# A change to a kernel

A Trainium2 kernel in Tile. Each change is traced through the code before it is run; then its result is given, and at the end why.

## The inputs

From the reference program:

~~~python
D_MODEL = 1024
BATCH = 1
SEQ = 512
DEPTH = 2
GRID_W = 64
CTX_LEN = 256
N_MIXERS = 3
EPS = 1e-6
POOL_WINDOWS = (2, 4, 8, 16)
POOL_GROUPS = 4
POOL_GW = D_MODEL // POOL_GROUPS
HEAD_DIM = 128
N_HEADS = D_MODEL // HEAD_DIM
N_KV_HEADS = N_HEADS // 2
QKV_WIDTH = (N_HEADS + 2 * N_KV_HEADS) * HEAD_DIM
ROPE_BASE = 10000.0
Q_BLOCK = 128
CHUNK = 128
GMLP_HALF = 2 * D_MODEL
GMLP_GROUPS = 8
GMLP_GW = GMLP_HALF // GMLP_GROUPS
D_FF = 4 * D_MODEL
kernel_name = "hybrid_pool_gqa_gmlp_dit_block"
_drawn_inputs = setup_inputs
def setup_inputs(seed: int = 0) -> dict:
    key = jax.random.key(seed)
    ks = jax.random.split(key, 24)
    f32 = jnp.float32
    D = D_MODEL
    nP, nA, nG = n_layers_of(0), n_layers_of(1), n_layers_of(2)
    def nrm(k, shape, s):
        return jax.random.normal(k, shape, f32) * s
    return {
        "x": nrm(ks[0], (BATCH, SEQ, D), 1.0),
        "c": nrm(ks[1], (BATCH, D), 1.0),
        "ctx": nrm(ks[2], (BATCH, CTX_LEN, D), 1.0),
        "c_ctx": nrm(ks[3], (D,), 1.0),
        "ada_w": nrm(ks[4], (DEPTH, D, 6 * D), 0.5 * D ** -0.5),
        "ada_b": nrm(ks[5], (DEPTH, 6 * D), 0.02),
        "norm_g": 1.0 + nrm(ks[6], (DEPTH, 2, D), 0.02),
        "mlp_w1": nrm(ks[7], (DEPTH, D, D_FF), D ** -0.5),
        "mlp_w2": nrm(ks[8], (DEPTH, D_FF, D), D_FF ** -0.5),
        "pool_w": nrm(ks[9], (nP, POOL_GROUPS, POOL_GW, POOL_GW), POOL_GW ** -0.5),
        "pool_scale": 1.0 + nrm(ks[10], (nP, D), 0.02),
        "attn_w_qkv": nrm(ks[11], (nA, D, QKV_WIDTH), D ** -0.5),
        "attn_w_o": nrm(ks[12], (nA, N_HEADS * HEAD_DIM, D), (N_HEADS * HEAD_DIM) ** -0.5),
        "attn_q_g": 1.0 + nrm(ks[13], (nA, HEAD_DIM), 0.02),
        "attn_k_g": 1.0 + nrm(ks[14], (nA, HEAD_DIM), 0.02),
        "gm_w_in": nrm(ks[15], (nG, D, 2 * GMLP_HALF), D ** -0.5),
        "gm_ln_g": 1.0 + nrm(ks[16], (nG, GMLP_HALF), 0.02),
        "gm_ln_b": nrm(ks[17], (nG, GMLP_HALF), 0.02),
        "gm_ws": nrm(ks[18], (nG, GMLP_GROUPS, CHUNK, CHUNK), CHUNK ** -0.5),
        "gm_bs": nrm(ks[19], (nG, GMLP_GROUPS, CHUNK), 0.02),
        "gm_w_out": nrm(ks[20], (nG, GMLP_HALF, D), GMLP_HALF ** -0.5),
        "final_g": 1.0 + nrm(ks[21], (D,), 0.02),
    }
def setup_inputs(seed=0):
    import zlib
    import numpy as np
    out = dict(_drawn_inputs(seed))
    spreads = {}
    factors = {'ctx': 5.938,
     'norm_g': 4.136,
     'pool_scale': 8.0,
     'attn_q_g': 26.809,
     'attn_k_g': 28.134,
     'final_g': 7.471}
    for name, (base, spread) in spreads.items():
        noise = np.random.default_rng([zlib.crc32(name.encode()), seed]).standard_normal(out[name].shape)
        drawn = base * np.exp(spread * noise) if base else spread * noise
        out[name] = __import__('jax').numpy.asarray(drawn.astype(out[name].dtype))
    for name, factor in factors.items():
        out[name] = (out[name] * factor).astype(out[name].dtype)
    return out
~~~

## The kernel

This version passes the check below. Parts that the changes do not touch are left out, as marked.

~~~python
import math
from contextlib import ExitStack
import concourse.bass as bass
import concourse.tile as tile
from concourse import mybir
from concourse._compat import with_exitstack
F32 = mybir.dt.float32
F32R = mybir.dt.float32r
AF = mybir.ActivationFunctionType
ALU = mybir.AluOpType
AX = mybir.AxisListType
P = 128
D = 1024
KT = D // P
SEQ = 512
CTX = 256
T = SEQ + CTX
FF = 4096
CH = 256
NCH = FF // CH
HD = 128
NH = 8
NKV = 4
EPS = 1e-6
WINDOWS = (2, 4, 8, 16)
PAD = 8
PADW = PAD + SEQ + PAD + CTX + PAD
LAT0 = PAD
CTX0 = PAD + SEQ + PAD
GRID_W = 64
PASSES = ((0, 0), (0, 1), (1, 0))
CG = 4
ADA_1 = (0, 2, 4, 5, 6, 1, 7, 3, 8, 9, 10, 11)
STRASSEN_FROM = (5, 4)
BEHIND = 600
@with_exitstack
def dit_block_kernel(ctx: ExitStack, tc: tile.TileContext, xT, cols, adab, adaw, w1, w2, wqkv, wo,
                     poolw, gvec, rope, edge, eye, out):
    nc = tc.nc
    act, dve, pool, pe = nc.scalar, nc.vector, nc.gpsimd, nc.tensor
    def sb(stack, name, bufs):
        return stack.enter_context(tc.tile_pool(name=name, bufs=bufs))
    const = sb(ctx, "const", 1)
    big = sb(ctx, "big", 1)
    wp = sb(ctx, "wp", 4)
    ap_ = sb(ctx, "ap", 2)
    rp = sb(ctx, "rp", 2)
    sc = sb(ctx, "sc", 4)
    sm = sb(ctx, "sm", 4)
    mc = sb(ctx, "mc", 5)
    raws = sb(ctx, "raws", 2)
    mm, aux = (ctx.enter_context(tc.tile_pool(name=n, bufs=b, space=bass.MemoryType.PSUM))
               for n, b in (("mm", 2), ("aux", 4)))
    scope = ExitStack()
    praws = sb(scope, "praws", 7)
    pp = sb(scope, "pp", 1)
    accp, rbp = (mc, "mc"), (rp, "r")
    uid = [0]
    def new(p, shape, dt, tag, bufs=None):
        uid[0] += 1
        kw = {"bufs": bufs} if bufs else {}
        return p.tile(shape, dt, tag=tag, name=f"{tag}{uid[0]}", **kw)
    def ps_mm():
        return new(mm, [P, 1024], F32, "mm")
    def ps_aux():
        return new(aux, [P, 512], F32, "aux")
    def hilo(hi, lo, src, lo_eng=dve):
        act.activation(hi, src, AF.Copy)
        lo_eng.tensor_tensor(lo, src, hi.bitcast(F32), op=ALU.subtract)
    ident = const.tile([P, P], F32, tag="ident", name="ident")
    nc.sync.dma_start(ident, eye)
    pcol = const.tile([P, 8, KT], F32, tag="pcol", name="pcol")
    nc.sync.dma_start(pcol, cols)
    h_lat = big.tile([P, KT, SEQ], F32, tag="h_lat", name="h_lat")
    h_ctx = big.tile([P, KT, CTX], F32, tag="h_ctx", name="h_ctx")
    praw = (praws, [P, 1024], F32, "praw")
    ada_acc = ada_r = None
    edges = pp.tile([P, 4, 2, PAD], F32, tag="edges", name="edges")
    nc.sync.dma_start(edges, edge)
    for k in range(0, KT, 2):
        nc.sync.dma_start(h_lat[:, k : k + 2], xT[:, k : k + 2, :SEQ])
        nc.sync.dma_start(h_ctx[:, k : k + 2], xT[:, k : k + 2, SEQ:])
    bcol = pp.tile([P, 2, 48], F32, tag="bcol", name="bcol")
    nc.sync.dma_start(bcol, adab)
# ... lines 85 to 88 left out
    pw = pp.tile([P, KT, 256], F32, tag="pw", name="pw")
# ... lines 90 to 95 left out
    ones_r = const.tile([P, P], F32R, tag="ones", name="ones")
# ... lines 97 to 100 left out
    neghalf = const.tile([P, 8], F32, tag="neghalf", name="neghalf")
    pool.memset(neghalf, -0.5)
    mod = [const.tile([P, 48, 2], F32, tag=f"mod{i}", name=f"mod{i}") for i in range(2)]
    dve.tensor_copy(mod[1], bcol[:, 1].unsqueeze(2).to_broadcast([P, 48, 2]))
    am = [[const.tile([P, KT, 2], F32, tag=f"am{i}{j}", name=f"am{i}{j}") for j in range(2)] for i in range(2)]
    gp = const.tile([P, KT, 2], F32, tag="gp", name="gp")
    s_f = const.tile([P, KT, 2], F32, tag="s_f", name="s_f")
# ... lines 108 to 115 left out
    dve.tensor_copy(s_w[:, :, :2], s_f)
    def load_w(src, lo_eng=dve, ring=None, raw=None):
        t = new(wp, [P, 2, 1024], F32R, "w")
        if raw is None:
            raw = new(*(ring or (raws, [P, 1024], F32, "raw")))
            nc.sync.dma_start(raw, src)
        hilo(t[:, 0], t[:, 1], raw, lo_eng)
        return t
    def a_scale(i, j, k0, k1):
        ns = 1 if i and j else 2
        g = pcol[:, 2 * i + j, k0:k1].unsqueeze(2).to_broadcast([P, k1 - k0, ns])
        s = (1 + 3 * j) * 8
        dve.scalar_tensor_tensor(am[i][j][:, k0:k1, :ns], mod[i][:, s + k0 : s + k1, :ns], 1.0, g, op0=ALU.add, op1=ALU.mult)
    def ada_done(i, b):
        k0 = 4 * (b % 2)
        if b // 2 in (1, 4):
            a_scale(i, b // 2 // 3, k0, k0 + 4)
        if i == 0 and b // 2 == 2:
            g = pcol[:, 4, k0 : k0 + 4].unsqueeze(2).to_broadcast([P, 4, 2])
            dve.tensor_tensor(gp[:, k0 : k0 + 4], mod[0][:, 16 + k0 : 20 + k0], g, op=ALU.mult)
    def ada0_block(b):
        ada0_done(b, ada0_products(b))
    def ada0_products(b):
        ps = ps_aux()
# ... lines 140 to 159 left out
    def ada0_done(b, row):
        pt = ps_aux()
        for c in range(4):
            pe.transpose(pt[:, c * P : c * P + P], row[:, c * P : c * P + P], ident)
        tmp = new(sm, [P, 4, 2], F32, "sm8")
        sums = pt.rearrange("p (c j s) -> p c s j", c=4, j=CG)[:, :, :2]
        dve.tensor_reduce(tmp, sums, axis=AX.X, op=ALU.add)
        bias = bcol[:, 0, 4 * b : 4 * b + 4].unsqueeze(2).to_broadcast([P, 4, 2])
        dve.tensor_tensor(mod[0][:, 4 * b : 4 * b + 4], tmp, bias, op=ALU.add)
        ada_done(0, b)
# ... lines 170 to 203 left out
    def hs(k0, k1, c0, n):
        if c0 < SEQ:
            return h_lat[:, k0:k1, c0 : c0 + n]
        return h_ctx[:, k0:k1, c0 - SEQ : c0 - SEQ + n]
    def new_m(name, ctx_too=True):
        parts = [[big.tile([P, KT, SEQ], F32R, tag=t, name=f"{name}_{t}") for t in ("m_hi", "m_lo")]]
        if ctx_too:
            parts.append([[mc.tile([P, 4, CTX], F32R, tag="mc", name=f"{name}_c{x}{i}") for i in range(2)] for x in range(2)])
        return parts
    def ms(m, x, k, c0, n):
        if c0 < SEQ:
            return m[0][x][:, k, c0 : c0 + n]
        k0, k = (k.start // 4, slice(k.start % 4, (k.stop - 1) % 4 + 1)) if isinstance(k, slice) else (k // 4, k % 4)
        return m[1][x][k0][:, k, c0 - SEQ : c0 - SEQ + n]
    def squares(acc, k, w, c0, n, place=None):
        if acc is None:
            acc = new(accp[0], [P, w, n], F32, accp[1]) if place is None else place
            act.activation(acc, hs(k, k + w, c0, n), AF.Square)
        else:
            sq = new(sc, [P, w, n], F32, "sc")
            act.activation(sq, hs(k, k + w, c0, n), AF.Square)
            dve.tensor_tensor(acc, acc, sq, op=ALU.add)
        return acc
    def all_squares(c0, n, place=None, k1=KT):
        acc, w = None, 512 // n if place is None else place.shape[1]
        for k in range(0, k1, w):
            acc = squares(acc, k, w, c0, n, place)
        return acc
    def rstd_cols(n, accs, ps):
        m = n // P
        sums = [acc[:, j] for acc in accs for j in range(acc.shape[1])]
        for i in range(m):
            for j, x in enumerate(sums):
                pe.matmul(ps[:, i : i + 1], x[:, i * P : i * P + P], ones[:, :1], start=j == 0, stop=j == len(sums) - 1)
        var = new(sm, [P, m], F32, "sm8")
        dve.tensor_scalar(var, ps[:, :m], 1.0 / D, EPS, op0=ALU.mult, op1=ALU.add)
        rr = new(sm, [P, m], F32, "sm8")
        pool.tensor_tensor(rr, var, neghalf[:, :m], op=ALU.pow)
        return rr
    def spread_rstd(n, accs, bank=None):
        ps, o = (ps_aux(), 256) if bank else (ps_mm(), 512)
        rr = rstd_cols(n, accs, ps)
        return spread(rr, n, ps[:, o : o + n])
    def spread(rr, n, ps):
        for i in range(n // P):
            pe.matmul(ps[:, i * P : i * P + P], rr[:, i : i + 1].to_broadcast([P, P]), ident, start=True, stop=True)
        return ps
    def rstd(c0, n, acc=None, place=None, bank=None):
        ps = spread_rstd(n, [all_squares(c0, n) if acc is None else acc], bank)
        rb = new(rbp[0], [P, n], F32, rbp[1]) if place is None else place
        act.activation(rb, ps, AF.Copy)
        return rb
    def modulated(i, j, ranges, m, both=True):
        for k in range(0, KT, 2):
            for c0, n, rb in ranges:
# ... lines 259 to 270 left out
            yield
    def norm_steps(i, j, c0, n, m, acc=None, place=None, bank=None):
        rb = rstd(c0, n, acc, place, bank)
        yield
        yield from modulated(i, j, [(c0, n, rb)], m)
    def step(steps):
        while steps:
            try:
                next(steps[0])
                return
            except StopIteration:
                steps.pop(0)
    def run(*steps):
        steps = list(steps)
        while steps:
            step(steps)
    def add_gated(dt, ps, gate, c0, n):
        s = 0 if c0 < SEQ else 1
        h = hs(dt, dt + 1, c0, n)[:, 0]
        dve.scalar_tensor_tensor(h, ps, gate[:, dt, s : s + 1], h, op0=ALU.mult, op1=ALU.add)
    def blocks_of(ranges):
        for c0, n in ranges:
            while n > 0:
                k = min(n, 512 - c0 % 512)
                yield c0, k
                c0, n = c0 + k, n - k
# ... lines 297 to 299 left out
        for _ in range(0, len(ws), 1024 // n):
# ... lines 301 to 312 left out
    def m1_done(outs, pss):
        for a, ps in zip(outs, pss):
            n = ps.shape[1]
            r = new(rp, [P, T], F32, "r")[:, :n]
            act.activation(r, ps, AF.Relu)
            hi = a[:, 0, :n]
            act.activation(hi, r, AF.Square)
            act.activation(r, r, AF.Square)
            dve.tensor_tensor(a[:, 1, :n], r, hi.bitcast(F32), op=ALU.subtract)
    def strassen_inputs(m, xs, tmp, cuts):
        def quarter(i, j):
            return [m[0][x][:, 4 * i : 4 * i + 4, 256 * j : 256 * j + 256] for x in range(2)]
        def total(dst, a, b, op):
            s, e = (new(tmp[0], [P, 4, 256], F32, tmp[1]) for _ in range(2))
            with tc.high_priority(offset=-BEHIND):
                for o, x in ((s, 0), (e, 1)):
                    dve.tensor_tensor(o, a[x].bitcast(F32), b[x].bitcast(F32), op=op)
                dve.tensor_tensor(s, s, e, op=ALU.add)
                hilo(dst[0], dst[1], s)
# ... lines 332 to 335 left out
        def steps(todo):
            for x in todo:
                total(*x)
                yield
        return (b22, b12, b21, b11, b7, b6, b1), [steps(sums[i:j]) for i, j in zip((0,) + cuts, cuts + (5,))]
    def m1_strassen(raw, inputs, a, op, m=None):
        op, eng = op(), pool if m else dve
        a11, a12, a21, a22 = (raw[:, i, 512 * j : 512 * j + 512] for i in range(2) for j in range(2))
        ps, px, py = ps_mm(), ps_aux(), ps_aux()
# ... lines 345 to 370 left out
        act.activation(t, q[:, 0::3], AF.Copy)
        c, d = (new(rp, [P, T], F32, "r")[:, :512].rearrange("p (q n) -> p q n", q=2) for _ in range(2))
        dve.tensor_tensor(c, q[:, 1:3], t, op=ALU.subtract)
        for i in range(2):
            dve.tensor_tensor(d[:, i], q[:, 2 - i], t[:, i], op=ALU.add)
        dve.tensor_tensor(d, d, px.rearrange("p (q n) -> p q n", q=2), op=ALU.add)
        dve.tensor_tensor(d, d, py[:, :256].unsqueeze(1).to_broadcast([P, 2, 256]), op=ALU.add)
        blocks = a.rearrange("p t x (b n) -> p (t x b) n", n=256)
        todo = [(c, c, 1, 5), (d, d, 0, 7)]
        if m:
            pc = ps_aux()
            for t, ws in enumerate(((got[1], got[7]), (got[8], got[2]))):
                for k in range(KT):
                    for wx in range(2):
                        for ax in range(2 - wx):
                            pe.matmul(pc[:, t * 256 : t * 256 + 256], ws[k // 4][:, wx, k % 4 * P : k % 4 * P + P],
                                      ms(m, ax, k, SEQ, CTX), start=k + wx + ax == 0, stop=k == KT - 1 and wx == 1)
            todo.append((new(sc, [P, 2, 256], F32, "sc"), pc.rearrange("p (q n) -> p q n", q=2), 2, 6))
        for r, src, o, stride in todo:
            hi, lo = (blocks[:, o + x : o + x + stride + 1 : stride] for x in (0, 3))
            act.activation(r, src, AF.Relu)
            act.activation(hi, r, AF.Square)
            act.activation(r, r, AF.Square)
            dve.tensor_tensor(lo, r, hi.bitcast(F32), op=ALU.subtract)
    beside = []
    def m2_chunk(ws, a, gate, ranges, side=None, start=(), at=6, each=None):
        blocks = list(blocks_of(ranges))
        for dt in range(KT):
# ... lines 399 to 404 left out
            if dt % 4 < 2:
                ps = ps_mm()
                places = [ps[:, c0 % SEQ + i * SEQ : c0 % SEQ + i * SEQ + n] for i, (c0, n) in enumerate(blocks)]
            else:
                places = [ps_aux()[:, :n] for _, n in blocks]
            for t in range(2):
                for wx in range(2):
                    lhs = ws[t][:, wx, dt * P : dt * P + P]
                    for ax in range(2 - wx):
                        for ps, (c0, n) in zip(places, blocks):
                            pe.matmul(ps, lhs, a[:, t, ax, c0 : c0 + n], start=t + wx + ax == 0,
                                      stop=t == 1 and wx == 1)
            for ps, (c0, n) in zip(places, blocks):
                add_gated(dt, ps, gate, c0, n)
            if each:
                each(dt)
    def mlp(i, m, total, last, first=None, between=None, ahead=None, strassen=None, acts=(), ws=()):
        gate = mod[i][:, 40:48]
        prev, acts, sides = None, list(acts), []
        for c in range(NCH):
            w2s = ()
            if prev is not None and 5 <= c < NCH - 1:
                w2s = [load_w(w2[i, 2 * c - 2 + t]) for t in range(2)]
            if not acts:
                several = 2 if first and c == 0 else 1
                acts = [new(ap_, [P, 2, 2, T], F32R, "act") for _ in range(several)]
                if strassen and c > 1 and c >= strassen[0]:
                    raw = strassen[2]()
                    for t in range(2):
                        nc.sync.dma_start(raw[:, t], w1[i, 2 * c + t])
                    m1_strassen(raw, inputs, acts[0], strassen[3], m if total > SEQ else None)
                    ws = ()
                else:
                    ws = ws or [load_w(w1[i, 2 * c + t]) for t in range(2 * several)]
                outs = [a[:, t] for a in acts for t in range(2)]
                if not ws:
                    pass
                elif several > 1:
                    m1_chunk(ws, outs, m, first)
                else:
                    for t in range(2):
                        m1_chunk(ws[t : t + 1], outs[t : t + 1], m, [[(0, total)]])
                ws = ()
            a = acts.pop(0)
            if between:
                between(c)
# ... lines 451 to 455 left out
            if prev is not None:
                side = [sides.pop(0)] if sides else []
                m2_chunk(w2s or [load_w(w2[i, 2 * c - 2 + t]) for t in range(2)], prev, gate, [(0, total)], side)
                run(*side)
            prev = a
        wa, wb = ([load_w(w2[i, 2 * c + t]) for t in range(2)] for c in (NCH - 2, NCH - 1))
        (rng, each, after), rest = last[0], last[1:]
        m2_chunk(wa, prev, gate, [rng])
        m2_chunk(wb, a, gate, [rng], each=each)
        side = []
        m2_chunk(wa, prev, gate, [(rest[0][0][0], sum(r[1] for r, _, _ in rest))], side, [after], 2)
        if ahead:
            ahead()
        after = ()
        for n, (rng, each, then) in enumerate(rest):
            m2_chunk(wb, a, gate, [rng], side, after, each=each)
            after = [then]
        run(*side)
        return after
    bands = pp.tile([P, 4, 3, P + 2 * PAD], F32, tag="bands", name="bands")
    steps = [pp.tile([P, P + 4 * PAD], F32, tag=f"step{i}", name=f"step{i}") for i in range(3)]
    for z in (0, P + 2 * PAD):
        pool.memset(steps[0][:, z : z + 2 * PAD], 0.0)
    dve.tensor_copy(steps[0][:, 2 * PAD : 2 * PAD + P], ident)
    cur, lo_, hi_ = steps[0], 0, P + 4 * PAD
    for g, win in enumerate(WINDOWS):
# ... lines 482 to 486 left out
        for e in range(3):
            todo = [(bands[:, g, e, 1:], cur[:, PAD + 1 : 3 * PAD + P], PAD + 1)]
            if e:
                o = PAD if e == 1 else P
                v = new(sm, [P, PAD], F32, "sm8")
                dve.tensor_tensor(v, cur[:, PAD + o : 2 * PAD + o], edges[:, g, e - 1], op=ALU.mult)
                todo.append((bands[:, g, e, o : o + PAD], v, PAD + o))
            for dst, src, o in todo:
                dve.scalar_tensor_tensor(dst, src, 1.0 / win, steps[0][:, o : o + dst.shape[1]], op0=ALU.mult, op1=ALU.subtract)
    segs = ((0, 0, SEQ), (1, SEQ, CTX))
    by_hand = ExitStack()
    by_hand.enter_context(tc.manual_schedule(engines={mybir.EngineType.PE}))
    turned = [big.tile([P, 4, D], F32, tag=t, name=f"turned_{t}") for t in ("m_hi", "m_lo")]
    accs = [None, None]
    for k in range(0, KT, 2):
        for s, c0, n in segs:
            ps = ps_aux() if s else ps_mm()
            for i in range(n // P):
                for kk in range(2):
                    pe.transpose(ps[:, i * 256 + kk * P : i * 256 + kk * P + P], hs(k + kk, k + kk + 1, c0 + i * P, P)[:, 0], ident)
            dst, src = turned[s][:, : n // P, k * P : k * P + 256], ps.rearrange("p (i c) -> p i c", c=256)
            if s:
                dve.tensor_copy(dst, src)
                accs[s] = squares(accs[s], k, 2, c0, n)
            else:
                act.activation(dst, src, AF.Copy)
                for kk in range(2):
                    accs[s] = squares(accs[s], k + kk, 1, c0, n)
    for s, c0, n in segs:
        rr = rstd_cols(n, [accs[s]], ps_aux())
        for i in range(n // P):
            t = turned[s][:, i]
            if i % 2:
                act.activation(t, t, AF.Copy, scale=rr[:, i : i + 1])
            else:
                dve.tensor_scalar(t, t, rr[:, i : i + 1], None, op0=ALU.mult)
    pooled = [new(ap_, [P, 2, 2, T], F32, "act").rearrange("p a b n -> p (a b) n") for _ in range(2)]
    def pool_tile(k):
        g, ps = k // 2, ps_mm()
        w = WINDOWS[g] // 2
        for s, c0, n in segs:
            for i in range(n // P):
                e = 1 if i == 0 else 2 if i == n // P - 1 else 0
                a = PAD if e == 1 else PAD + 1 - w
                b = PAD + P if e == 2 else PAD + P + w
                o = c0 + i * P - PAD
                pe.matmul(ps[:, o + a : o + b], turned[s][:, i, k * P : k * P + P], bands[:, g, e, a:b],
                          start=i == 0, stop=i == n // P - 1, skip_group_check=True)
        dst = pooled[k // 4][:, k % 4]
        if k % 2:
            act.activation(dst, ps[:, :T], AF.Copy)
        else:
            dve.tensor_copy(dst, ps[:, :T])
    aw = [new(wp, [P, KT, 256], F32, "w") for _ in range(2)]
    def scaled_weights(k0, k1):
        for k in range(k0, k1):
            act.activation(aw[0][:, k], pw[:, k], AF.Copy, scale=am[0][0][:, k, 0:1])
            dve.tensor_scalar(aw[1][:, k], pw[:, k], am[0][0][:, k, 1:2], None, op0=ALU.mult)
    accs = [None, None]
    def mix(dt):
        ps = ps_mm()
        for s, c0, n in segs:
            for kc in range(2):
                k = dt // 2 * 2 + kc
                pe.matmul(ps[:, c0 : c0 + n], aw[s][:, k, dt % 2 * P : dt % 2 * P + P], pooled[k // 4][:, k % 4, c0 : c0 + n],
                          start=kc == 0, stop=kc == 1)
        return ps
    tails = []
    def mixed(dt, ps):
        for s, c0, n in segs:
            add_gated(dt, ps[:, c0 : c0 + n], gp, c0, n)
            if dt < KT - 1:
                accs[s] = squares(accs[s], dt, 1, c0, n)
            else:
                tails.append(new(sc, [P, 1, n], F32, "sc"))
                act.activation(tails[s], hs(dt, dt + 1, c0, n), AF.Square)
    row = ada0_products(2)
# ... lines 564 to 568 left out
    for b, tag in ((6, "m_hi"), (8, "m_lo")):
        landing[b] = big.tile([P, 4, D], F32, tag=tag, name=f"block{b}")
    for dt in range(8):
# ... lines 572 to 574 left out
        if dt == KT - 1:
            ws = [load_w(w1[0, t]) for t in range(2)]
        ps = mix(dt)
        if dt % 2 == 0:
            ada0_done(b, row)
            if b == 3:
                scaled_weights(4, 8)
        mixed(dt, ps)
    row = ada0_products(8)
    by_hand.enter_context(tc.manual_schedule(engines={mybir.EngineType.DVE, mybir.EngineType.Activation}))
    stats = ps_aux()
    rrs = [rstd_cols(n, [accs[s], tails[s]], stats[:, 4 * s : 4 * s + n // P]) for s, _, n in segs]
    ada0_done(8, row)
    row = ada0_products(7)
    rbs = [spread(rrs[s], n, ps_aux()[:, :n]) for s, _, n in segs]
    m = new_m("m")
    units = [u for k in range(0, KT, 2) for u in ((0, k, 1), (0, k + 1, 1), (1, k, 2))]
    act0 = new(ap_, [P, 2, 2, T], F32R, "act")
    pss = [ps_mm()[:, :T] for _ in range(2)]
    held = {}
    def normed(u):
        s, k, w = units[u]
        _, c0, n = segs[s]
        t = held[u] = new(sc, [P, w, n], F32, "sc")
        if s:
            dve.tensor_tensor(t, hs(k, k + w, c0, n), rbs[s].unsqueeze(1).to_broadcast([P, w, n]), op=ALU.mult)
        else:
            dve.scalar_tensor_tensor(t[:, 0], hs(k, k + 1, c0, n)[:, 0], am[0][1][:, k, :1], rbs[s], op0=ALU.mult, op1=ALU.mult)
    def moved(u):
        s, k, w = units[u]
        _, c0, n = segs[s]
        t, hi = held[u], ms(m, 0, slice(k, k + w), c0, n)
        if s:
            for x in range(w):
                act.activation(t[:, x], t[:, x], AF.Identity, scale=am[0][1][:, k + x, 1:2], bias=mod[0][:, 24 + k + x, 1:2])
            act.activation(hi, t, AF.Copy)
        else:
            act.activation(hi, t, AF.Identity, bias=mod[0][:, 24 + k, :1])
    def used(u):
        s, k0, w = units[u]
        _, c0, n = segs[s]
        k = slice(k0, k0 + w)
        t, hi, lo = held.pop(u), ms(m, 0, k, c0, n).bitcast(F32), ms(m, 1, k, c0, n)
        if s:
            dve.tensor_tensor(lo, t, hi, op=ALU.subtract)
        else:
            dve.scalar_tensor_tensor(lo, t, mod[0][:, 24 + k0, :1], hi, op0=ALU.add, op1=ALU.subtract)
        for k in range(k0, k0 + w):
            for wt, ps in zip(ws, pss):
                for wx in range(2):
                    for ax in range(2 - wx):
                        pe.matmul(ps[:, c0 : c0 + n], wt[:, wx, k * P : k * P + P], ms(m, ax, k, c0, n),
                                  start=k + wx + ax == 0, stop=k == KT - 1 and wx == 1)
    for u in range(len(units) + 2):
        if u < len(units):
# ... lines 630 to 634 left out
        if u == 1:
            last = ada0_products(9)
            ada0_done(7, row)
        elif u == 3:
            ada0_done(9, last)
    ws = [load_w(w1[0, 2 + t]) for t in range(2)]
    by_hand.close()
    m1_done([act0[:, t] for t in range(2)], pss)
    def rest_of_shift():
        rest = s_w[:, :, :2]
        dve.tensor_tensor(rest, mod[0][:, :KT], mod[0][:, :KT], op=ALU.subtract)
        ps = ps_aux()
        for kc in range(2):
            for g in range(4):
                o = g * (P // CG)
                pe.matmul(ps[o : o + P // CG, :256], s_w[:, 2 * g + kc], pw[:, 2 * g + kc], start=kc == 0, stop=kc == 1)
        row = new(sc, [P, 256], F32, "sc")
        act.activation(row, ps[:, :256], AF.Copy)
        pt = ps_aux()
        for d in range(2):
            pe.transpose(pt[:, d * P : d * P + P], row[:, d * P : d * P + P], ident)
        left = new(sm, [P, 4, 2, 2], F32, "sm16", 2)
        dve.tensor_tensor(left, pt[:, :256].rearrange("p (d g s) -> p g d s", d=2, g=4)[:, :, :, :2],
# ... lines 658 to 662 left out
    def between0(c):
        if c == 0:
            ada0_block(10)
            ada0_block(11)
        if c == 1:
            ada0_block(0)
            ada0_block(1)
            rest_of_shift()
        if 2 <= c < 14:
            beside.append(ada1_block(ADA_1[c - 2]))
            step(beside)
    parts = {}
    def lazy_m(name, ctx_too):
        if name not in parts:
            parts[name] = new_m(name, ctx_too)
        return parts[name]
    spot = {}
    def to_attn(c0, n):
        def place():
            if c0 not in spot:
                if c0 == SEQ:
                    spot[c0] = new(mc, [P, 2, 2, n], F32, "mc")
                else:
                    t = new(ap_, [P, 4, 2, n], F32, "act")
                    spot[0], spot[256] = t[:, :2], t[:, 2:]
            return spot[c0]
        def each(dt):
            if dt % 2:
                squares(place()[:, 0] if dt > 1 else None, dt - 1, 2, c0, n, place()[:, 0])
        def after():
            yield from norm_steps(1, 0, c0, n, lazy_m("a", True), place()[:, 0], place()[:, 1, 0])
        return (c0, n), each, after()
    last = [to_attn(SEQ, CTX), to_attn(0, 256), to_attn(256, 256)]
    kws = []
    def strassen0(m):
        nonlocal scope, praw, ada_acc, ada_r
        scope.close()
        scope = ExitStack()
        xsp, opp, rawp = sb(scope, "xs", 1), sb(scope, "op", 3), sb(scope, "pair", 1)
        xs = [xsp.tile([P, 2, 4, 256], F32R, tag=f"xs{i}", name=f"xs0{i}") for i in range(3)]
        praw = (raws, [P, 1024], F32, "raw")
        ada_acc = new(mc, [P, 2, 512], F32, "mc")
        ada_r = [xsp.tile([P, 512], F32R, tag=f"ada{x}", name=f"ada{x}") for x in range(2)]
        def op():
            got = {}
            def tile_of(n):
                for key, pair in (("a", (1, 2)), ("b", (7, 8))):
                    if n in pair:
                        if key not in got:
                            got[key] = new(wp, [P, 2, 2, 512], F32R, "w")
                        return got[key][:, n - pair[0]]
                return new(opp, [P, 2, 512], F32R, "op")
            return tile_of
        return STRASSEN_FROM[0], strassen_inputs(m, xs, (opp, "op"), (0, 1, 3)), lambda: new(rawp, [P, 2, 1024], F32, "pair"), op
    norm = mlp(0, m, T, last, between=between0, strassen=strassen0, acts=[act0], ws=ws, ahead=lambda: kws.extend(load_w(wqkv[u]) for u in range(2)))
    am_ = lazy_m("a", True)
    scope.close()
    scope = ExitStack()
    kvp = sb(scope, "kvp", 1)
    accp = rbp = (mc, "mc")
    kk = kvp.tile([P, 2, NKV, T], F32R, tag="k", name="k")
    v = kvp.tile([P, 2, 6, NKV * HD], F32R, tag="v", name="v")
    tabs = big.tile([P, 4, 4, HD], F32, tag="h_ctx", name="tabs")
    scale = HD ** -0.5
    def project(ws, ps, width, tt):
        for k in range(KT):
            u, o = k * width // 1024, k * width % 1024
            for ax in range(2):
                lhs = ms(am_, ax, k, tt * P, P)
                for wx in range(2 - ax):
                    pe.matmul(ps, lhs, ws[u][:, wx, o : o + width], start=k + ax + wx == 0, stop=k == KT - 1 and ax == 1)
    def inv_rms(x, n):
        sq = new(sc, [P, n, HD], F32, "sc")
        ss = new(sm, [P, n], F32, "sm8")
        for i in range(n):
            act.activation(sq[:, i], x[:, i], AF.Square, accum_out=ss[:, i : i + 1])
        dve.tensor_scalar(ss, ss, 1.0 / HD, EPS, op0=ALU.mult, op1=ALU.add)
        rr = new(sm, [P, n], F32, "rr", 4)
        pool.tensor_tensor(rr, ss, neghalf[:, :n], op=ALU.pow)
        return rr
    def rotated(ps, kind, t0, t, h):
        x = new(sc, [P, t, h, HD], F32, "sc")
        y = new(sc, [P, t, h, HD], F32, "sc")
        cos, sin = (tabs[:, 2 * kind + i, t0 : t0 + t] for i in range(2))
        p = ps.rearrange("p (t h c) -> p t h c", t=t, h=h)
        dve.tensor_tensor(x, p, cos.unsqueeze(2).to_broadcast([P, t, h, HD]), op=ALU.mult)
        for i, o in ((0, 64), (64, 0)):
            dve.tensor_tensor(y[:, :, :, i : i + 64], p[:, :, :, o : o + 64],
                              sin[:, :, i : i + 64].unsqueeze(2).to_broadcast([P, t, h, 64]), op=ALU.mult)
        dve.tensor_tensor(x, x, y, op=ALU.add)
        return x
    def k_tile(ws, tt):
        ps = ps_aux()
        project(ws, ps, NKV * HD, tt)
        yield
        ph = ps.rearrange("p (h c) -> p h c", h=NKV)
        rr = inv_rms(ph, NKV)
        if tt < SEQ // P:
            x = rotated(ps, 1, tt, 1, NKV)[:, 0]
        else:
            x = new(sc, [P, NKV, HD], F32, "sc")
            dve.tensor_tensor(x, ph, gk.unsqueeze(1).to_broadcast([P, NKV, HD]), op=ALU.mult)
        dve.tensor_tensor(x, x, rr.unsqueeze(2).to_broadcast([P, NKV, HD]), op=ALU.mult)
        yield
        pt = ps_aux()
        for h in range(NKV):
            pe.transpose(pt[:, h * P : h * P + P], x[:, h], ident)
        hi, lo = (kk[:, i, :, tt * P : tt * P + P] for i in range(2))
        hilo(hi, lo, pt.rearrange("p (h t) -> p h t", h=NKV))
    def v_tile(ws, tt):
        ps = ps_aux()
        project(ws, ps, NKV * HD, tt)
        hilo(v[:, 0, tt], v[:, 1, tt], ps)
    def q_steps(ws, half, key):
        ps = ps_aux()
        for t in range(2):
            project(ws, ps[:, t * 256 : t * 256 + 256], 256, 2 * half + t)
            yield
        rr = inv_rms(ps.rearrange("p (n c) -> p n c", n=4), 4)
        sr = new(sm, [P, 2, 4], F32, "sr", 4)
        pool.tensor_scalar(sr[:, 0], rr, scale, None, op0=ALU.mult)
        pool.tensor_scalar(sr[:, 1], rr, -scale, None, op0=ALU.mult)
        x = rotated(ps, 0, 2 * half, 2, 2)
        yield
        pt = ps_aux()
        for h in range(2):
            for t in range(2):
                pe.transpose(pt[:, h * 256 + t * P : h * 256 + t * P + P], x[:, t, h], ident)
        q = new(mc, [P, 2, 2, 256], F32R, "mc")
        hilo(q[:, 0], q[:, 1], pt.rearrange("p (h t) -> p h t", h=2))
        qs[key] = (q, sr)
    def scores(g, half, i, st):
        j, qq = i // 2, i % 2
        q, sr = qs[g, half]
        c = 2 * qq + j
        ps = ps_mm()
        for n, (qx, kx) in enumerate(PASSES):
            lhs = q[:, qx, j, qq * P : qq * P + P]
            pe.matmul(ps[:, :SEQ], lhs, kk[:, kx, g, :SEQ], start=n == 0, stop=n == 2)
            pe.matmul(ps[:, SEQ:T], lhs, kk[:, kx, g, SEQ:], start=n == 0, stop=n == 2)
        mx = new(sm, [P, 1], F32, "mx")
        dve.tensor_reduce(mx, ps[:, :T], axis=AX.X, op=ALU.max)
        nb = new(sm, [P, 1], F32, "nb")
        dve.tensor_tensor(nb, mx, sr[:, 1, c : c + 1], op=ALU.mult)
        pr = new(rp, [P, T], F32, "r")
        rs = new(sm, [P, 1], F32, "rs")
        act.activation(pr, ps[:, :T], AF.Exp, scale=sr[:, 0, c : c + 1], bias=nb, accum_out=rs)
        ri = new(sm, [P, 1], F32, "ri")
        dve.reciprocal(ri, rs)
        dve.tensor_scalar(pr, pr, ri, None, op0=ALU.mult)
        st[i] = pr
    def turn(i, st):
        if i % 2 == 0:
            st["pT", i // 2] = new(ap_, [P, 2, 6, 256], F32R, "act")
        pT, pr, qq = st["pT", i // 2], st.pop(i), i % 2
        for b in range(2):
            pt = ps_aux()
            for k in range(3):
                o = (3 * b + k) * P
                pe.transpose(pt[:, k * P : k * P + P], pr[:, o : o + P], ident)
            hi, lo = (pT[:, x, 3 * b : 3 * b + 3, qq * P : qq * P + P] for x in range(2))
            hilo(hi, lo, pt[:, : 3 * P].rearrange("p (k q) -> p k q", k=3))
    def values(g, j, st):
        if j == 0:
            st["o"] = new(mc, [P, 2, 2, 256], F32R, "mc")
        o, pT = st["o"], st.pop(("pT", j))
        po = ps_aux()
        for px in range(2):
            for k in range(6):
                for vx in range(2 - px):
                    pe.matmul(po[:, :256], v[:, vx, k, g * HD : g * HD + HD], pT[:, px, k],
                              start=k + vx + px == 0, stop=k == 5 and px == 1)
        hilo(o[:, 0, j], o[:, 1, j], po[:, :256])
    def out_steps(half, o, ws, after):
        c0 = half * 256
        for dt in range(KT):
            ps = ps_aux()
            for ax in range(2):
                for j in range(2):
                    for wx in range(2 - ax):
                        pe.matmul(ps[:, :256], ws[j][:, wx, dt * P : dt * P + P], o[:, ax, j],
                                  start=j + wx + ax == 0, stop=j == 1 and ax == 1)
            add_gated(dt, ps[:, :256], mod[1][:, 16:24], c0, 256)
            if dt % 3 == 2:
                yield
        if after:
            yield
            yield from after(c0, 256)
    def to_mlp(c0, n):
        return norm_steps(1, 1, c0, n, lazy_m("m2", False), bank=c0 > 0)
    TILES = (4, 5, 0, 1, 2, 3)
    ws = kws + [load_w(wqkv[u]) for u in range(2, 4)]
    angles = new(raws, [P, 2, 4, HD], F32, "raw")
    nc.sync.dma_start(angles, rope)
    grow = new(raws, [P, 4, HD], F32, "raw")
    nc.sync.dma_start(grow, gvec)
    gk = const.tile([P, HD], F32, tag="gk", name="gk")
    nc.sync.dma_start(gk, gvec[:, 2])
    for x in (2, 3, 0, 1):
        dve.tensor_tensor(tabs[:, x], angles[:, x % 2], grow[:, x].unsqueeze(1).to_broadcast([P, 4, HD]), op=ALU.mult)
    def q_fill(g, ws):
        return [q_steps(ws, half, (g, half)) for half in range(2)]
    qs = {}
    ks = [k_tile(ws, tt) for tt in TILES]
# ... lines 867 to 869 left out
            run(ks[n - 2])
        next(x)
        for _ in range(1 + 2 * (n > 0)):
            step(norm)
    run(ks[4])
    prev = ks[5]
    fill = q_fill(0, [load_w(wqkv[8 + u]) for u in range(2)])
    ws = []
    for n in range(2):
        next(fill[n])
        next(fill[n])
        run(prev)
        next(fill[n])
        prev = fill[n]
        ws.extend(load_w(wqkv[4 + 2 * n + u]) for u in range(2))
    st, late, pend, wos = {}, [], [], None
    for n, tt in enumerate(TILES):
        v_tile(ws, tt)
        run(prev)
        if n in (2, 4):
            scores(0, 0, n // 2 - 1, st)
    fill = []
    for n in range(8 * NKV):
        g, half, i = n // 8, n // 4 % 2, n % 4
        if i == 0 and half == 0 and g + 1 < NKV:
            fill = q_fill(g + 1, [load_w(wqkv[8 + 2 * (g + 1) + u], pool) for u in range(2)])
        if 0 < n < 8 * NKV - 1:
            scores((n + 1) // 8, (n + 1) // 4 % 2, (n + 1) % 4, st)
        if i < 2 or g == NKV - 1:
            step(late)
            step(late)
        elif i == 2:
            step(fill[:1])
            step(fill[:1])
        if i == 1 and n > 1:
            run(*prev)
        if half == 0 and i == 1:
            wos = [load_w(wo[2 * g + j], (dve, pool)[j]) for j in range(2)]
        if pend:
            pend.pop()()
        turn(i, st)
        def pair_done(g=g, half=half, i=i, ws=wos):
            values(g, i // 2, st)
            if i == 3:
                late.append(out_steps(half, st["o"], ws, to_mlp if g == NKV - 1 else None))
        if i % 2:
            pend.append(pair_done)
        if i == 3:
            prev, fill = fill[:1], fill[1:]
    pend.pop()()
    run(*late)
    scope.close()
    scope = ExitStack()
    accp, rbp = (sb(scope, "ss", 2), "ss"), (rp, "r")
    fin = sb(scope, "fin", 2)
    xsp = sb(scope, "xs", 1)
    def strassen1(m):
        def op():
            spare = new(big, [P, 2, 2, 512], F32R, "h_ctx")
            return lambda n: new(mc, [P, 2, 512], F32R, "mc") if n < 5 else spare[:, n - 5]
        xs = [xsp.tile([P, 2, 4, 256], F32R, tag=f"xs{i}", name=f"xs{i}") for i in range(3)]
        return STRASSEN_FROM[1], strassen_inputs(m, xs, (mc, "mc"), (1, 3)), lambda: new(fin, [P, 2, 1024], F32, "fin"), op
    def finish(c0, n):
        got = {}
        def each(dt):
            if dt == 0:
                got["t"] = new(fin, [P, KT, n], F32, "fin")
            got["acc"] = squares(got.get("acc"), dt, 1, c0, n)
        def after():
            rb, t, eng = spread_rstd(n, [got["acc"]]), got["t"], dve
            for k in range(KT):
                act.activation(t[:, k], hs(k, k + 1, c0, n)[:, 0], AF.Copy, scale=pcol[:, 5, k : k + 1])
            if c0 == 0:
                src, rb, eng = rb, new(rp, [P, n], F32, "r"), pool
                act.activation(rb, src, AF.Copy)
            for k in range(0, KT, 2):
                eng.tensor_tensor(t[:, k : k + 2], t[:, k : k + 2], rb.unsqueeze(1).to_broadcast([P, 2, n]), op=ALU.mult)
                nc.sync.dma_start(out[:, k : k + 2, c0 : c0 + n], t[:, k : k + 2])
                yield
        return (c0, n), each, after()
    run(*mlp(1, lazy_m("m2", False), SEQ, [finish(0, 256), finish(256, 256)], first=[[(0, 256)], [(256, 256)]], strassen=strassen1))
    scope.close()
def _col(a):
    import numpy as np
    a = np.asarray(a)
    return np.moveaxis(a.reshape(a.shape[:-1] + (a.shape[-1] // P, P)), -1, 0)
def _halves(a):
    return a.reshape(a.shape[:-1] + (-1, 2, 2, 32)).swapaxes(-3, -2).reshape(a.shape)
def arrays_of(inputs):
    import numpy as np
    x, ctx = np.asarray(inputs["x"])[0], np.asarray(inputs["ctx"])[0]
    xt = np.concatenate([x, ctx], 0).T.reshape(KT, P, T).transpose(1, 0, 2)
    ng = np.asarray(inputs["norm_g"])
    cols = np.stack([ng[0, 0], ng[0, 1], ng[1, 0], ng[1, 1], np.asarray(inputs["pool_scale"])[0],
# ... lines 964 to 969 left out
    units = []
    for o, width in [(D, 512), (D + 512, 512)] + [(256 * g, 256) for g in range(NKV)]:
        n = 1024 // width
        w = wq[:, o : o + width].reshape(KT // n, n, P, width).transpose(0, 2, 1, 3)
        units.extend(w.reshape(KT // n, P, 1024))
    wg = np.stack(units)
    wo = np.asarray(inputs["attn_w_o"])[0].reshape(NH, HD, D)
# ... lines 977 to 979 left out
    half = HD // 2
# ... lines 981 to 995 left out
def kernel(**inputs):
# ... lines 997 to 1001 left out
    for i, a in enumerate(arrays_of(inputs)):
        named[f"in_{i}_dram"] = a
        args.append(nc.dram_tensor(f"in_{i}_dram", a.shape, F32, kind="ExternalInput").ap())
    args.append(nc.dram_tensor("out_0_dram", (P, KT, SEQ), F32, kind="ExternalOutput").ap())
# ... lines 1006 to 1011 left out
~~~

## The check

Each version is built for the chip and then run in the instruction-level simulator with its race detector on. The run must end, and the outputs must be finite and agree with the reference within bounds. A version can fail by a data race, a semaphore race, a deadlock, NaN or inf, wrong values, a read of memory that it has not written, or a refusal by the build. The simulator fills memory that was never written with NaN and refuses most reads of bytes that still belong to an earlier tile. Tile gives a tile its slot at its first write; tiles of one tag take their slots in the order in which the code first writes them, while other ready work may be reordered; a deadlock over slots is found when the kernel is built.

## Change 1, to the kernel above

~~~diff
--- before.py
+++ after.py
@@ -43,7 +43,6 @@
     const = sb(ctx, "const", 1)
     big = sb(ctx, "big", 1)
     wp = sb(ctx, "wp", 4)
-    ap_ = sb(ctx, "ap", 2)
     rp = sb(ctx, "rp", 2)
     sc = sb(ctx, "sc", 4)
     sm = sb(ctx, "sm", 4)
@@ -55,11 +54,19 @@
     praws = sb(scope, "praws", 7)
     pp = sb(scope, "pp", 1)
     accp, rbp = (mc, "mc"), (rp, "r")
-    uid = [0]
+    acts2 = big.tile([P, 2, 4 * T], F32R, tag="act", name="act")
+    uid = [0, 0]
     def new(p, shape, dt, tag, bufs=None):
         uid[0] += 1
         kw = {"bufs": bufs} if bufs else {}
         return p.tile(shape, dt, tag=tag, name=f"{tag}{uid[0]}", **kw)
+    def new_act(shape=(2, 2, T), dt=F32R):
+        uid[0] += 1
+        a, b, c = shape
+        t = acts2[:, uid[1] % 2]
+        uid[1] += 1
+        t = t[:, : a * b * c]
+        return (t if dt == F32R else t.bitcast(dt)).rearrange("p (a b c) -> p a b c", a=a, b=b, c=c)
     def ps_mm():
         return new(mm, [P, 1024], F32, "mm")
     def ps_aux():
@@ -427,7 +434,7 @@
                 w2s = [load_w(w2[i, 2 * c - 2 + t]) for t in range(2)]
             if not acts:
                 several = 2 if first and c == 0 else 1
-                acts = [new(ap_, [P, 2, 2, T], F32R, "act") for _ in range(several)]
+                acts = [new_act() for _ in range(several)]
                 if strassen and c > 1 and c >= strassen[0]:
                     raw = strassen[2]()
                     for t in range(2):
@@ -520,7 +527,7 @@
                 act.activation(t, t, AF.Copy, scale=rr[:, i : i + 1])
             else:
                 dve.tensor_scalar(t, t, rr[:, i : i + 1], None, op0=ALU.mult)
-    pooled = [new(ap_, [P, 2, 2, T], F32, "act").rearrange("p a b n -> p (a b) n") for _ in range(2)]
+    pooled = [new_act(dt=F32).rearrange("p a b n -> p (a b) n") for _ in range(2)]
     def pool_tile(k):
         g, ps = k // 2, ps_mm()
         w = WINDOWS[g] // 2
@@ -589,7 +596,7 @@
     rbs = [spread(rrs[s], n, ps_aux()[:, :n]) for s, _, n in segs]
     m = new_m("m")
     units = [u for k in range(0, KT, 2) for u in ((0, k, 1), (0, k + 1, 1), (1, k, 2))]
-    act0 = new(ap_, [P, 2, 2, T], F32R, "act")
+    act0 = new_act()
     pss = [ps_mm()[:, :T] for _ in range(2)]
     held = {}
     def normed(u):
@@ -683,7 +690,7 @@
                 if c0 == SEQ:
                     spot[c0] = new(mc, [P, 2, 2, n], F32, "mc")
                 else:
-                    t = new(ap_, [P, 4, 2, n], F32, "act")
+                    t = new_act((4, 2, n), F32)
                     spot[0], spot[256] = t[:, :2], t[:, 2:]
             return spot[c0]
         def each(dt):
@@ -718,7 +725,7 @@
     am_ = lazy_m("a", True)
     scope.close()
     scope = ExitStack()
-    kvp = sb(scope, "kvp", 1)
+    kvp, op_ = sb(scope, "kvp", 1), sb(scope, "o", 1)
     accp = rbp = (mc, "mc")
     kk = kvp.tile([P, 2, NKV, T], F32R, tag="k", name="k")
     v = kvp.tile([P, 2, 6, NKV * HD], F32R, tag="v", name="v")
@@ -812,42 +819,36 @@
         dve.tensor_scalar(pr, pr, ri, None, op0=ALU.mult)
         st[i] = pr
     def turn(i, st):
-        if i % 2 == 0:
-            st["pT", i // 2] = new(ap_, [P, 2, 6, 256], F32R, "act")
-        pT, pr, qq = st["pT", i // 2], st.pop(i), i % 2
+        pr, j, qq = st.pop(i), i // 2, i % 2
         for b in range(2):
             pt = ps_aux()
             for k in range(3):
                 o = (3 * b + k) * P
                 pe.transpose(pt[:, k * P : k * P + P], pr[:, o : o + P], ident)
-            hi, lo = (pT[:, x, 3 * b : 3 * b + 3, qq * P : qq * P + P] for x in range(2))
+            hi, lo = (pT[:, x, 3 * b : 3 * b + 3, j, qq * P : qq * P + P] for x in range(2))
             hilo(hi, lo, pt[:, : 3 * P].rearrange("p (k q) -> p k q", k=3))
-    def values(g, j, st):
-        if j == 0:
-            st["o"] = new(mc, [P, 2, 2, 256], F32R, "mc")
-        o, pT = st["o"], st.pop(("pT", j))
+    def values(g, half, o):
         po = ps_aux()
         for px in range(2):
             for k in range(6):
                 for vx in range(2 - px):
-                    pe.matmul(po[:, :256], v[:, vx, k, g * HD : g * HD + HD], pT[:, px, k],
+                    pe.matmul(po, v[:, vx, k, g * HD : g * HD + HD], pT[:, px, k].rearrange("p j q -> p (j q)"),
                               start=k + vx + px == 0, stop=k == 5 and px == 1)
-        hilo(o[:, 0, j], o[:, 1, j], po[:, :256])
-    def out_steps(half, o, ws, after):
-        c0 = half * 256
+        hilo(*(o[:, x, :, half * 256 : half * 256 + 256] for x in range(2)), po.rearrange("p (j q) -> p j q", j=2))
+    def out_steps(c0, n, o, ws, after=None):
         for dt in range(KT):
-            ps = ps_aux()
+            ps = ps_aux()[:, :n]
             for ax in range(2):
                 for j in range(2):
                     for wx in range(2 - ax):
-                        pe.matmul(ps[:, :256], ws[j][:, wx, dt * P : dt * P + P], o[:, ax, j],
+                        pe.matmul(ps, ws[j][:, wx, dt * P : dt * P + P], o[:, ax, j, c0 : c0 + n],
                                   start=j + wx + ax == 0, stop=j == 1 and ax == 1)
-            add_gated(dt, ps[:, :256], mod[1][:, 16:24], c0, 256)
-            if dt % 3 == 2:
+            add_gated(dt, ps, mod[1][:, 16:24], c0, n)
+            if n == SEQ or dt % 3 == 2:
                 yield
         if after:
             yield
-            yield from after(c0, 256)
+            yield from after(c0, n)
     def to_mlp(c0, n):
         return norm_steps(1, 1, c0, n, lazy_m("m2", False), bank=c0 > 0)
     TILES = (4, 5, 0, 1, 2, 3)
@@ -882,7 +883,8 @@
         next(fill[n])
         prev = fill[n]
         ws.extend(load_w(wqkv[4 + 2 * n + u]) for u in range(2))
-    st, late, pend, wos = {}, [], [], None
+    st, late, pend, wos, o = {}, [], [], None, None
+    pT = acts2.rearrange("p s n -> p (s n)").rearrange("p (x k j q) -> p x k j q", x=2, k=6, j=2)
     for n, tt in enumerate(TILES):
         v_tile(ws, tt)
         run(prev)
@@ -892,7 +894,7 @@
     for n in range(8 * NKV):
         g, half, i = n // 8, n // 4 % 2, n % 4
         if i == 0 and half == 0 and g + 1 < NKV:
-            fill = q_fill(g + 1, [load_w(wqkv[8 + 2 * (g + 1) + u], pool) for u in range(2)])
+            fill = q_fill(g + 1, [load_w(wqkv[8 + 2 * (g + 1) + u]) for u in range(2)])
         if 0 < n < 8 * NKV - 1:
             scores((n + 1) // 8, (n + 1) // 4 % 2, (n + 1) % 4, st)
         if i < 2 or g == NKV - 1:
@@ -904,16 +906,19 @@
         if i == 1 and n > 1:
             run(*prev)
         if half == 0 and i == 1:
-            wos = [load_w(wo[2 * g + j], (dve, pool)[j]) for j in range(2)]
+            o = new(op_, [P, 2, 2, SEQ], F32R, "o")
+            wos = [load_w(wo[2 * g + j]) for j in range(2)]
         if pend:
             pend.pop()()
         turn(i, st)
-        def pair_done(g=g, half=half, i=i, ws=wos):
-            values(g, i // 2, st)
-            if i == 3:
-                late.append(out_steps(half, st["o"], ws, to_mlp if g == NKV - 1 else None))
-        if i % 2:
-            pend.append(pair_done)
+        def half_done(g=g, half=half, ws=wos, o=o):
+            values(g, half, o)
+            if g == NKV - 1:
+                late.append(out_steps(half * 256, 256, o, ws, to_mlp))
+            elif half:
+                late.append(out_steps(0, SEQ, o, ws))
+        if i == 3:
+            pend.append(half_done)
         if i == 3:
             prev, fill = fill[:1], fill[1:]
     pend.pop()()
~~~

### Trace

1. Hunks in order.
- Pool `ap` (2 slots, tag "act") is removed.
- `acts2`, one tile `[P, 2, 4*T]` in `big`, is added. `new_act` hands out its halves by `uid[1] % 2`.
- `mlp`, `pooled`, `act0` and the `spot` tile now take views from `new_act`.
- A pool "o" with one slot is opened in `scope` beside `kvp`.
- `turn` writes a single pT view over all of `acts2`, with j as a separate axis.
- `values` handles a whole half in a 512-column matmul into one aux bank and writes the `[P, 2, 2, SEQ]` tile o.
- `out_steps` takes `c0, n` and yields after every dt when n is 512.
- The pool engine no longer computes lo for the q and wo weights.
- The pended closure now runs once per half.

2. Shapes of the halves. 4*T = 3072 elements, 12288 bytes, and (2, 2, 768) fills it exactly. `spot` asks for (4, 2, 256) = 2048 elements, inside the half. F32R and F32 are both 4 bytes, so the bitcast preserves size. pT needs 2·6·2·256 = 6144 = 2·3072 elements. All views fit.

3. Could the parity choose a half that is still read? Calls are `pooled` 0 and 1, `act0` index 2 (half 0), c=1 index 3 (half 1), c=7 index 9 (half 1), c=14 index 16 (half 0), c=15 index 17 (half 1). `act0` is written by `m1_done`, after `mix` has read `pooled`. In the chunk loop, c=2 writes half 0 after `m2_chunk` for chunk 0, which ran while c was 1. `spot` is index 18, half 0, and is taken at dt == 1 of the first `m2_chunk(wb, a, ...)` over rest. The reads of prev (half 0) are all in the `m2_chunk(wa, prev, ...)` written above it, and a sits in half 1. Overlapping accesses to one tile are ordered in code order, so the halves are safe.

4. Layer 1 restarts with `several` = 2 (indices 19 and 20: halves 1 and 0), then c=2 takes index 21. `acts.pop(0)` uses 19, then 20, and chunk 0 has been read by `m2_chunk` before index 21 is written. Sound.

5. Is `spot` finished before pT overwrites it? `norm` has one rb yield and four `modulated` yields. The key loop makes 1 + 5·3 = 16 step calls if its trips follow `1 + 2 * (n > 0)`, more than five. Its head is left out, but the queries' first `turn` is written after it in any case. `project` for the last key tile also precedes it.

6. pT across halves: `turn(3)` at n=3 completes half 0. At n=4 `pend.pop()()` runs `values` before `turn(0)` rewrites the same bytes. The reads precede the writes in code order. Matmul N = 2·256 = 512 fp32, one bank; `[P, 512]` is the aux tile. Hi/lo columns: `o[:, x, :, half*256 : +256]` is (2, 256) against po as (2, 256). They match.

7. Does the single o slot close a cycle? Group 0's half 1 is pended at n=7 and popped at n=8, after that trip's `step(late)`. Eight dts follow: n=9 does 0 and 1, n=12 does 2 and 3. Then n=12 pops `values(1, 0, o)`, the first write of the new o tile. Dts 4 and 5 come at n=13, 6 and 7 at n=16. So the new tile's first write must wait for reads of the old tile that stand later in the code.

8. Step 7 followed further: the held write keeps one aux bank (po) of four. The late dts need `wos` of group 0, old o and an aux bank. The intervening transposes need aux banks and pT, whose readers were the `values` matmuls, already issuable. Nothing in that path reads the new o; its first reader comes after n=16. Other ready work may be reordered, so three banks suffice if slots come from a free pool. The `wo` weights of group 1 are first needed after those dts. A cycle is possible only with stricter slot handling; it is not established.

9. Space in the attention phase, bytes per partition.
- `big`: h_lat 16384, h_ctx 8192, m_hi 16384, m_lo 16384, act 24576 = 81920.
- `wp`: 4·8192 = 32768, total 114688.
- `rp`: 2·3072 = 6144, total 120832.
- `sc`: 4·2048 = 8192, total 129024.
- `mc`: 5·4096 = 20480, total 149504.
- `raws`: 2·4096 = 8192, total 157696.
- `kvp`: k 2·4·768·4 = 24576 and v 2·6·512·4 = 24576, total 206848.
- Pool "o": 2·2·512·4 = 8192, total 215040.

10. The Trainium skill's page "SBUF — State Buffer" gives 224 KiB active less 16 KiB of descriptor scratch, 212992 bytes. The sum already exceeds that by 2048 before `const` and `sm`. Visible `const` tiles: ident 512, pcol 256, ones 512, neghalf 32, mod 768, am 256, gp and s_f 128, gk 512, near 3 KiB; `sm` adds about 2 KiB. That puts the need near 220000.

11. Does the passing version agree with that limit? Without "o" it has 206848 plus about 5 KiB, near 212000: just inside. The strassen0 phase has xs 24576, ada 4096, op 12288 and pair 8192 = 49152, the same as `kvp`. The limit is consistent with both phases. `ap` before was 2·12288 = 24576, so moving it to `big` returns nothing, and `mc` keeps its five slots although o left it. Could closed scopes help? `scope.close()` before `kvp` already returned the strassen0 pools, and they are not in the sum. Part of `kernel` is left out, so a smaller scratch reservation cannot be excluded.

12. Remaining places: `load_w` without pool runs the subtraction on DVE with SBUF operands, legal. `hilo` from po reads PSUM on ACT, and on DVE with one PSUM input, legal. `half_done` binds o and wos by default at each trip, and o is assigned at n=1, before n=3. Values map to the same heads and query columns as before.

13. Weighing: layout, parity and value order hold. The early write of the one-slot o in groups 1 and 2 is a possible slot cycle, ranked second. The 8192-byte pool takes the attention phase over the SBUF budget on every schedule, so a refusal for space while building is the expected first failure.

Verdict before the run: the build refuses it (chance of passing: 20 in 100).

### Result

The version was refused by the build.

~~~text
ValueError: Not enough space for pool "o" with 8 kb per partition, max_allocated=0 in MemoryType.SB. There was 0.9375 kb per partition left
  Pool allocated at kernel.py:42
  line 1012, in kernel: dit_block_kernel(tc, *args)
~~~

## Trying a fix

Steps 9 and 10 found this: pool "o" asks for 8 kb and the message leaves 0.9375 kb, so 7.0625 kb is missing. Its contents once lived in `mc`; o as hi and lo tiles of 4096 bytes fits that pool's existing slots.

~~~diff
--- before.py
+++ after.py
@@ -726,5 +726,5 @@
     scope.close()
     scope = ExitStack()
-    kvp, op_ = sb(scope, "kvp", 1), sb(scope, "o", 1)
+    kvp = sb(scope, "kvp", 1)
     accp = rbp = (mc, "mc")
     kk = kvp.tile([P, 2, NKV, T], F32R, tag="k", name="k")
@@ -835,5 +835,5 @@
                     pe.matmul(po, v[:, vx, k, g * HD : g * HD + HD], pT[:, px, k].rearrange("p j q -> p (j q)"),
                               start=k + vx + px == 0, stop=k == 5 and px == 1)
-        hilo(*(o[:, x, :, half * 256 : half * 256 + 256] for x in range(2)), po.rearrange("p (j q) -> p j q", j=2))
+        hilo(*(o[x][:, :, half * 256 : half * 256 + 256] for x in range(2)), po.rearrange("p (j q) -> p j q", j=2))
     def out_steps(c0, n, o, ws, after=None):
         for dt in range(KT):
@@ -842,5 +842,5 @@
                 for j in range(2):
                     for wx in range(2 - ax):
-                        pe.matmul(ps, ws[j][:, wx, dt * P : dt * P + P], o[:, ax, j, c0 : c0 + n],
+                        pe.matmul(ps, ws[j][:, wx, dt * P : dt * P + P], o[ax][:, j, c0 : c0 + n],
                                   start=j + wx + ax == 0, stop=j == 1 and ax == 1)
             add_gated(dt, ps, mod[1][:, 16:24], c0, n)
@@ -907,5 +907,5 @@
             run(*prev)
         if half == 0 and i == 1:
-            o = new(op_, [P, 2, 2, SEQ], F32R, "o")
+            o = [new(mc, [P, 2, SEQ], F32R, "mc") for _ in range(2)]
             wos = [load_w(wo[2 * g + j]) for j in range(2)]
         if pend:
~~~

No byte is added to the passing version's pools. The risk moves to the five `mc` slots. At n=12 they hold `q(1,1)`, two tiles of the old o and two of the new, exactly five. `q(2,0)` at n=13 then waits for the scores at n=14, which need neither that slot nor the held aux bank. Later groups repeat this count, and the last one adds acc and rb after its queries are spent. A hidden slot cycle or race is the remaining doubt. Chance of passing: 80 in 100.

The patched version was refused by the build.

~~~text
DOES NOT COMPILE: [INTERNAL_ERROR] [NCC_INLA001] Unhandled exception with message: === BIR verification failed ===
Reason: Instruction output is consumed by FP32r matmult I-1204 but is not rounded to FP32r
Instruction: I-342
Opcode: TensorCopy
Instruction Source: (TensorCopy: I-342)Source Kernel "kernel:"File "kernel.py",line 546
Output index: 0
Argument AP:
Access Pattern: [[6144,128],[1,768]]
Offset: 0
Memory Location: {act_91}@SB<0,19488>(128x24576)#Internal DebugInfo: <act_91||[128, 2, 3072]>
[cut]
~~~

### A second try, on top of the first

The space refusal is gone, and a fault it hid shows. The build refuses TensorCopy I-342, the write of `pooled` in `pool_tile`: its output lies in `act_91`, [128, 2, 3072], and FP32r matmul I-1204 consumes that location without rounding. `acts2` is one F32R tile, and `new_act(dt=F32)` merely bitcasts it, so `pooled` is written as plain F32 into the location that the MLP and attention matmuls read as F32R. `spot` slips alike through `new_act((4, 2, n), F32)`. Rounding either would lose bits. A repair can give each use a tile with its own dtype in the same two places. Parity can choose between two tags in `big`, and pT divides exactly by x into two tiles of 3072 elements. Tags in `big` such as m_hi already serve F32 and F32R tiles in turn. The message is cut.

~~~diff
--- before.py
+++ after.py
@@ -55,5 +55,4 @@
     pp = sb(scope, "pp", 1)
     accp, rbp = (mc, "mc"), (rp, "r")
-    acts2 = big.tile([P, 2, 4 * T], F32R, tag="act", name="act")
     uid = [0, 0]
     def new(p, shape, dt, tag, bufs=None):
@@ -63,9 +62,7 @@
     def new_act(shape=(2, 2, T), dt=F32R):
         uid[0] += 1
-        a, b, c = shape
-        t = acts2[:, uid[1] % 2]
+        side = uid[1] % 2
         uid[1] += 1
-        t = t[:, : a * b * c]
-        return (t if dt == F32R else t.bitcast(dt)).rearrange("p (a b c) -> p a b c", a=a, b=b, c=c)
+        return new(big, [P, *shape], dt, f"act{side}")
     def ps_mm():
         return new(mm, [P, 1024], F32, "mm")
@@ -826,5 +823,5 @@
                 o = (3 * b + k) * P
                 pe.transpose(pt[:, k * P : k * P + P], pr[:, o : o + P], ident)
-            hi, lo = (pT[:, x, 3 * b : 3 * b + 3, j, qq * P : qq * P + P] for x in range(2))
+            hi, lo = (pT[x][:, 3 * b : 3 * b + 3, j, qq * P : qq * P + P] for x in range(2))
             hilo(hi, lo, pt[:, : 3 * P].rearrange("p (k q) -> p k q", k=3))
     def values(g, half, o):
@@ -833,5 +830,5 @@
             for k in range(6):
                 for vx in range(2 - px):
-                    pe.matmul(po, v[:, vx, k, g * HD : g * HD + HD], pT[:, px, k].rearrange("p j q -> p (j q)"),
+                    pe.matmul(po, v[:, vx, k, g * HD : g * HD + HD], pT[px][:, k].rearrange("p j q -> p (j q)"),
                               start=k + vx + px == 0, stop=k == 5 and px == 1)
         hilo(*(o[x][:, :, half * 256 : half * 256 + 256] for x in range(2)), po.rearrange("p (j q) -> p j q", j=2))
@@ -885,5 +882,5 @@
         ws.extend(load_w(wqkv[4 + 2 * n + u]) for u in range(2))
     st, late, pend, wos, o = {}, [], [], None, None
-    pT = acts2.rearrange("p s n -> p (s n)").rearrange("p (x k j q) -> p x k j q", x=2, k=6, j=2)
+    pT = [new(big, [P, 6, 2, 256], F32R, f"act{x}") for x in range(2)]
     for n, tt in enumerate(TILES):
         v_tile(ws, tt)
~~~

Each location now has one dtype: `pooled` and `spot` are F32, and every tile a matmul takes as F32R is written as F32R. Space stays two slots of 12288 bytes. A new tile now waits for all uses of the previous one of its tag; in parity order those uses stand earlier in the code, `spot` included, since it follows prev's last reads. The risks left are the slots of the two new tags in `big`, and a fault in values or ordering hidden until now. Chance of passing: 82 in 100.

The patched version passed the check.

The run confirms both patches together: the space fits, the dtype refusal is gone, and no slot cycle or race shows; the patched version was not run on a chip. It cures both faults for the check and keeps the 512-column `values` and the alternating halves. It gives up the single `acts2` tile: a new tile waits for all uses of its tag's previous tile. The first forecast's "Later groups repeat this count" fails at n=28, where the old o is already read.

## Why change 1 failed

Two rules decide it, both from the build's messages. Pools open together must fit the partition; the 208 KiB total is from a skill page. Before the change, o took slots of `mc`, which was already paid for, while `mc` keeps its five slots when o leaves. `ap` at 2·12288 bytes and `acts2` at 24576 are equal, so that move frees nothing.

The second rule, as the message puts it for a TensorCopy, is that an instruction output consumed by an F32R matmul must be rounded to F32R. The build applied it to the whole tile's location, although the code writes `act0` over the F32 data of `pooled` before the MLP matmuls read that half. A bitcast view keeps the tile and so does not separate the uses. Before the change each use had its own tile from `new(ap_, ...)`, with its own dtype, in a slot that the tiles took in turn.

On a chip. The build refuses this version, so no program exists and nothing reaches a chip.

The trace in hindsight. Steps 9 and 10 decided the first refusal; the need with `const` and `sm` fits their "near 220000". The message settles step 11's doubt about a smaller scratch reservation.

Step 2 holds on sizes, but equal size does not settle which dtype a location may be written as, and the second refusal turned on that.

The parity order of steps 3 and 4 passed in the patched version, where it picks a tag in `big` and slot waits join the order by bytes. Step 8's cycle was never run with a one-slot "o"; the patched version has o as a pair among the five `mc` slots, and no cycle was found there. Step 5 rested partly on the left-out head of the key loop.

To carry over. When a change gives a tile its own pool instead of a slot in a shared one, add up the pools open in that phase, since the shared pool keeps its size as long as another tile of that tag is as large. When it merges tiles into one, check the dtype of every write as well as the bytes: separate tiles may take one slot in turn as F32 and F32R, but a bitcast view stays in the location that the F32R matmuls read.
